# Transformer trunk of attention, gated convolution and retention layers

A Trainium2 kernel in Tile, and a series of changes to it. Each change is traced through the code, then its result is given.

The kernel turns every projection matrix into a list of pieces. For each piece, a slab loaded on the sync queue is split into a high part `wh` and a low part `wl`, and TensorE sums three products per operand pair into PSUM. All matmul chunks and many small steps share four "acc" banks, with two "s" and two "t" banks beside them. After each piece the main loop calls the piece's `after`, issues deferred work from `side` up to a cost budget, and then takes at most one closure each from `slow` and `rare`. In `layer_b` the deferred work holds the transposes, the 31 convolution taps per chunk, the layer-norm sums and the gating that feeds the output projection. `tc.manual_schedule()` keeps the issue order as written, and a tile takes its slot at its first write.

## The inputs

The reference program's inputs, by name, type and shape:

~~~text
x: float32 [1, 256, 2048]
positions: int32 [1, 256]
norm_w: float32 [4, 2048]
final_norm_w: float32 [2048]
a_w_in: float32 [2, 2048, 10240]
a_w_out: float32 [2, 1024, 2048]
b_w_in: float32 [1, 2048, 6144]
b_conv_w: float32 [1, 31, 2048]
b_conv_b: float32 [1, 2048]
b_ln_w: float32 [1, 2048]
b_ln_b: float32 [1, 2048]
b_w_out: float32 [1, 2048, 2048]
c_w_in: float32 [1, 2048, 12288]
c_w_out: float32 [1, 4096, 2048]
~~~

## The kernel

This version passes the check below. Parts that the changes do not touch are left out, as marked.

~~~python
import math
from collections import deque
from contextlib import ExitStack
import numpy as np
import concourse.bass as bass
from concourse import mybir
from concourse._compat import with_exitstack
F32 = mybir.dt.float32
F32R = mybir.dt.float32r
I32 = mybir.dt.int32
AF = mybir.ActivationFunctionType
OP = mybir.AluOpType
PSUM = bass.MemoryType.PSUM
D = 2048
S = 256
KT = D // 128
EPS = 1e-6
NEG = -1e30
A_GCOLS = 3072
A_QKV = 9216
TAPS = 31
BUD = 4.7
BUD2 = 5.5
LOV = 46
NARROW = 4
PAD = TAPS - 1
NH_C = 8
TWO_PI = 2.0 * math.pi
PI_LO = 3.1415925
CW1 = 6.28125
CW2 = float(np.float32(math.floor((TWO_PI - CW1) * 2.0 ** 17) / 2.0 ** 17))
CW3 = float(np.float32(TWO_PI - CW1 - CW2))
MAGIC = 12582912.0
class Piece:
    def __init__(self, src, kk, n, mm, after=None, before=None, lo="v", budget=3.0):
        self.src, self.kk, self.n = src, kk, n
        self.mm, self.after, self.before, self.lo, self.budget = mm, after, before, lo, budget
        self.prep = None
@with_exitstack
def tile_hybrid_trunk(ctx: ExitStack, tc, x, positions, norm_w, final_norm_w, a_w_in, a_w_out,
                      b_w_in, b_conv_w, b_conv_b, b_ln_w, b_ln_b, b_w_out, c_w_in, c_w_out,
                      ident_d, mask_d, decay_d, freq_d, out):
    nc = tc.nc
    T, V, A, G = nc.tensor, nc.vector, nc.scalar, nc.gpsimd
    glob = ctx.enter_context(tc.tile_pool(name="glob", bufs=1))
    wpool = ctx.enter_context(tc.tile_pool(name="w", bufs=3))
    psum = ctx.enter_context(tc.tile_pool(name="psum", bufs=1, space=PSUM))
    ctx.enter_context(tc.manual_schedule())
    def ps_acc():
        return psum.tile([128, 512], F32, name="ps_acc", tag="acc", bufs=4)
    def ps_s():
        return psum.tile([128, 512], F32, name="ps_s", tag="s", bufs=2)
    def ps_t():
        return psum.tile([128, 512], F32, name="ps_t", tag="t", bufs=2)
    ident = glob.tile([128, 128], F32, name="ident")
    ones = glob.tile([128, 128], F32, name="ones")
    eps = glob.tile([128, 1], F32, name="eps")
    masks = glob.tile([128, 768], F32, name="masks")
    nw = glob.tile([128, KT, 4], F32, name="nw")
    bw = glob.tile([128, KT, 34], F32, name="bw")
    ropeA = glob.tile([32, 2, S], F32, name="ropeA")
    ropeC = glob.tile([128, 2, S], F32, name="ropeC")
    rstd = glob.tile([128, S], F32, name="rstd")
    rstd_p = glob.tile([128, S], F32, name="rstd_p")
    rcol = glob.tile([128, 2], F32, name="rcol")
    ssq = glob.tile([128, 2, S], F32, name="ssq")
    freq = glob.tile([128, 4], F32, name="freq")
    X = [glob.tile([128, 2, S], F32, name=f"x{i}") for i in range(8)]
    XHL = [glob.tile([128, 2, 2, S], F32R, name=f"xhl{i}") for i in range(8)]
    side, slow, rare = deque(), deque(), deque()
    scope = {}
    def open_scope(name, ntmp=5):
        def f():
            scope["ntmp"] = ntmp
            flush()
            if "stack" in scope:
                scope["stack"].close()
            st = ExitStack()
            scope["stack"] = st
            scope["pool"] = st.enter_context(tc.tile_pool(name=name, bufs=1, reuse_waits="tile"))
        return f
    def lt(shape, dt, tag, bufs=1):
        return scope["pool"].tile(shape, dt, name=tag, tag=tag, bufs=bufs)
    def tmp(shape):
        return lt(shape, F32, "tmp", scope["ntmp"])
    def push(cost, fn, brk=False, front=False):
        (side.appendleft if front else side.append)((cost, fn, brk))
    def pop(budget, avail):
        done = False
        while side and avail > 0 and (side[0][0] <= budget or not done):
            c, fn, brk = side.popleft()
            fn()
            done = True
            budget -= c
            avail -= 1
            if brk:
                break
    def flush():
        while side or slow or rare:
            for q in (slow, rare):
                if q:
                    q.popleft()()
            if side:
                side.popleft()[1]()
    def mm_ws(np_, p, kts, hold, xs, nb=1):
        def f(wh, wl):
            if p == 0:
                hold["ps"] = [ps_acc() for _ in range(nb)]
            last = p == np_ - 1
            kk = len(kts)
            order = [(nt, i) for nt in range(2 * nb) for i in range(kk)]
            if hold.get("kouter") and p == 0:
                order = [(nt, i) for i in range(kk) for nt in range(2 * nb)]
            for nt, i in order:
                xh, xl = xs(kts[i])
                ps = hold["ps"][nt // 2][:, (nt % 2) * S:(nt % 2 + 1) * S]
                w_h = wh[:, i, nt * 128:(nt + 1) * 128]
                w_l = wl[:, i, nt * 128:(nt + 1) * 128]
                st = p == 0 and nt % 2 == 0 and i == 0
                T.matmul(ps, w_h, xh, start=st, stop=False, skip_group_check=True)
                T.matmul(ps, w_h, xl, start=False, stop=False, skip_group_check=True)
                T.matmul(ps, w_l, xh, start=False, stop=last and i == kk - 1, skip_group_check=True)
        return f
    def mm_xs2(np_, p, kts, hold, xs):
        def f(wh, wl):
            if p == 0:
                hold["ps"] = [ps_acc()]
            kk = len(kts)
            for t in range(2):
                for i in range(kk):
                    ps = hold["ps"][0][:, t * 256:(t + 1) * 256]
                    xh, xl = (v[:, t * 128:(t + 1) * 128] for v in xs(kts[i]))
                    T.matmul(ps, xh, wh[:, i, :], start=p == 0 and t == 0 and i == 0, stop=False,
                             skip_group_check=True)
                    T.matmul(ps, xh, wl[:, i, :], start=False, stop=False, skip_group_check=True)
                    T.matmul(ps, xl, wh[:, i, :], start=False, stop=p == np_ - 1 and i == kk - 1,
                             skip_group_check=True)
        return f
    def mm_xs(np_, p, kts, hold, xs):
        def f(wh, wl):
            if p == 0:
                hold["ps"] = [ps_acc(), ps_acc()]
            kk = len(kts)
            order = [(i, t) for i in range(kk) for t in range(2)]
            if p == np_ - 1:
                order = [(i, t) for t in range(2) for i in range(kk)]
            for i, t in order:
                ps = hold["ps"][t]
                xh, xl = (v[:, t * 128:(t + 1) * 128] for v in xs(kts[i]))
                T.matmul(ps, xh, wh[:, i, :], start=p == 0 and i == 0, stop=False)
                T.matmul(ps, xh, wl[:, i, :], start=False, stop=False)
                T.matmul(ps, xl, wh[:, i, :], start=False, stop=p == np_ - 1 and i == kk - 1)
        return f
    def x_of(kt):
        return XHL[kt // 2][:, kt % 2, 0], XHL[kt // 2][:, kt % 2, 1]
    pieces = []
    def wslab(w, kt0, kk, c0, n):
        return w[kt0 * 128:(kt0 + kk) * 128, c0:c0 + n].rearrange("(k p) n -> p k n", p=128)
    def chunk_ws(w, c0, nk, after, xs=x_of, kt0=0, before=None, lo=lambda p: "v", budget=3.0, hold=None,
                 mm=None):
        hold = {} if hold is None else hold
        mm = mm or mm_ws
        np_ = nk // 8
        for p in range(np_):
            kts = list(range(p * 8, p * 8 + 8))
            pieces.append(Piece(wslab(w, kt0 + p * 8, 8, c0, 256), 8, 256, mm(np_, p, kts, hold, xs),
                                after=(lambda: after(hold["ps"][0])) if p == np_ - 1 else None,
                                before=before if p == 0 else None, lo=lo(p), budget=budget))
    def group_ws(w, c0, nk, after, xs, before=None, budget=3.0, lo=lambda p: "v"):
        holds = [{}, {}]
        np_ = nk // 4
        for p in range(np_):
            kts = list(range(p * 4, p * 4 + 4))
            for e in range(2):
                def done(e=e):
                    for b in range(2):
                        after(c0 // 256 + 2 * e + b, holds[e]["ps"][b])
                pieces.append(Piece(wslab(w, p * 4, 4, c0 + e * 512, 512), 4, 512,
                                    mm_ws(np_, p, kts, holds[e], xs, nb=2),
                                    after=done if p == np_ - 1 else None,
                                    before=before if p == 0 and e == 0 else None, lo=lo(p), budget=budget))
    def defer_first(n0, s1, s2, last=1):
        pieces[n0 + last].prep = s1
        def f(after=pieces[n0 + last].after):
            s2()
            after()
        pieces[n0 + last].after = None
        pieces[n0 + last + 1].prep = f
    def chunk_xs(w, c0, nk, after, xs=x_of, before=None, lo=lambda p: "v", budget=3.0):
        hold = {}
        np_ = nk // 4
        for p in range(np_):
            kts = list(range(p * 4, p * 4 + 4))
            pieces.append(Piece(wslab(w, p * 4, 4, c0, 512), 4, 512, mm_xs(np_, p, kts, hold, xs),
                                after=(lambda: after(hold["ps"])) if p == np_ - 1 else None,
                                before=before if p == 0 else None, lo=lo(p), budget=budget))
    def row2(r):
        return r[:, None, :].to_broadcast([128, 2, S])
    def v3(ap):
        return ap.rearrange("p (n t) -> p n t", n=2)
    def norm_stats(perm_in, want_perm, want_col):
        def s1():
            ps = ps_t()
            for j in range(2):
                T.matmul(ps[:, 0:S], ones, ssq[:, j], start=j == 0, stop=j == 1)
            dst = rstd_p if perm_in else rstd
            A.activation(dst, ps[:, 0:S], AF.Sqrt, bias=eps)
            V.reciprocal(dst, dst)
            if want_perm and not perm_in:
                V.tensor_copy(rstd_p.rearrange("p (a b m) -> p a b m", a=4, b=4),
                              rstd.rearrange("p (m b a) -> p a b m", b=4, a=4))
        def s2():
            src = rstd_p if want_perm else rstd
            ps = ps_t()
            for t in range(2):
                T.transpose(ps[:, t * 128:(t + 1) * 128], src[:, t * 128:(t + 1) * 128], ident)
            V.tensor_copy(rcol, ps[:, 0:S].rearrange("p (t q) -> p t q", t=2)[:, :, 0])
        return s1, (s2 if want_col else None)
    def accum_ssq(c, sq):
        if c == 0:
            G.tensor_copy(ssq, sq)
        else:
            G.tensor_tensor(ssq, ssq, sq, op=OP.add)
    late = {}
    def new_x(c, ps, layer, perm):
        V.tensor_tensor(X[c], v3(ps), X[c], op=OP.add)
        if layer is None:
            return
        w = [nw[:, 2 * c + j, layer:layer + 1] for j in range(2)]
        hold = {}
        def hi():
            if perm:
                xw = hold["xw"] = tmp([128, 2, S])
                for j in range(2):
                    A.activation(xw[:, j].rearrange("p (a b m) -> p a b m", a=4, b=4),
                                 X[c][:, j].rearrange("p (m b a) -> p a b m", b=4, a=4), AF.Copy, scale=w[j])
                A.activation(XHL[c][:, :, 0], xw, AF.Copy)
            else:
                for j in range(2):
                    A.activation(XHL[c][:, j, 0], X[c][:, j], AF.Copy, scale=w[j])
            hold["sq"] = tmp([128, 2, S])
            A.activation(hold["sq"], X[c], AF.Square)
        def lo():
            if perm:
                V.tensor_tensor(XHL[c][:, :, 1], hold["xw"], XHL[c][:, :, 0].bitcast(F32), op=OP.subtract)
            else:
                for j in range(2):
                    V.scalar_tensor_tensor(XHL[c][:, j, 1], X[c][:, j], w[j], XHL[c][:, j, 0].bitcast(F32),
                                           op0=OP.mult, op1=OP.subtract)
            accum_ssq(c, hold["sq"])
        def both(prev):
            if prev:
                prev()
            hi()
        prev = late.pop("lo", None)
        if c < 7:
            late["lo"] = lo
            slow.append(lambda: both(prev))
        else:
            while slow:
                slow.popleft()()
            both(prev)
            lo()
    def rope_tables(dst, P, pos, f, sgn):
        a = tmp([128, S])[:P]
        n = tmp([128, S])[:P]
        V.tensor_scalar(a, pos, f, None, op0=OP.mult)
        V.tensor_scalar(n, a, 1.0 / TWO_PI, MAGIC, op0=OP.mult, op1=OP.add)
        V.tensor_scalar(n, n, MAGIC, None, op0=OP.subtract)
        for c in (CW1, CW2, CW3):
            V.scalar_tensor_tensor(a, n, -c, a, op0=OP.mult, op1=OP.add)
# ... lines 272 to 278 left out
    def load_pos(perm):
        pi = lt([128, S], I32, "tmp", scope["ntmp"])
        A.dma_start(pi, bass.AP(tensor=positions.tensor, offset=positions.offset, ap=[[0, 128], [1, S]]))
        pf = tmp([128, S])
        if perm:
            V.tensor_copy(pf.rearrange("p (a b m) -> p a b m", a=4, b=4),
                          pi.rearrange("p (m b a) -> p a b m", b=4, a=4))
        else:
            V.tensor_copy(pf, pi)
        return pf
    tc_open = []
    def layer_a(L, wi, wo, first, next_layer, final):
        st = {}
        VT, QK, ZT, OT = {}, {}, {}, {}
        def enter():
            open_scope("start" if first else f"a{L}", 7)()
            if first:
                start()
        def start():
# ... lines 298 to 317 left out
            B_ = {}
            def prep(c4):
# ... lines 320 to 326 left out
                for c in (2 * c4, 2 * c4 + 1):
# ... lines 328 to 331 left out
                    for j in range(2):
                        w = nw[:, 2 * c + j, L:L + 1]
                        V.scalar_tensor_tensor(XHL[c][:, j, 1], p3[:, j], w, XHL[c][:, j, 0].bitcast(F32),
                                               op0=OP.mult, op1=OP.subtract)
            def keep(c4):
                for c in (2 * c4, 2 * c4 + 1):
                    p3 = v3(B_[c])
                    sq = tmp([128, 2, S])
                    A.activation(sq, B_[c], AF.Square)
                    accum_ssq(c, sq)
                    for j in range(2):
                        V.tensor_copy(X[c][:, j].rearrange("p (m b a) -> p a b m", b=4, a=4),
                                      p3[:, j].rearrange("p (a b m) -> p a b m", a=4, b=4))
# ... lines 345 to 366 left out
        def params():
            pos, par = {}, []
            for h in range(2):
# ... lines 370 to 375 left out
                par.append(t)
            def turn(h):
                ps = ps_t()
                for i in range(8):
                    T.transpose(ps[:, i * 34:(i + 1) * 34], par[h][:, i * 128:(i + 1) * 128], ident[:34, :34])
                V.tensor_copy(bw[:, h * 8:(h + 1) * 8], ps[:, 0:272].rearrange("p (k c) -> p k c", c=34))
# ... lines 382 to 388 left out
        def after_v(g, half):
            def f(ps):
                v = lt([128, 2, 512], F32, "v", 7)
                VT[g, half] = v
                A.activation(v[:, 0], ps[0], AF.Copy, scale=rcol[:, 0:1])
                V.tensor_scalar(v[:, 1], ps[1], rcol[:, 1:2], None, op0=OP.mult)
            return f
        def after_qk(g, w, hp):
            def f(ps):
                q = lt([128, 2, S], F32, "qk", 8)
                QK[g, w, hp] = q
                V.tensor_tensor(q, v3(ps), row2(rstd_p), op=OP.mult)
                sw = tmp([128, 2, S])[:32]
                V.stream_shuffle(sw, q[:32], [(i + 16) % 32 for i in range(32)])
                G.tensor_tensor(q[:32], q[:32], ropeA[:, 0:1].to_broadcast([32, 2, S]), op=OP.mult)
                G.tensor_tensor(sw, sw, ropeA[:, 1:2].to_broadcast([32, 2, S]), op=OP.mult)
                G.tensor_tensor(q[:32], q[:32], sw, op=OP.add)
            return f
        def attention(hp):
            units = [(h, qt) for h in range(2) for qt in range(2)]
            U = {}
            scale = 128.0 ** -0.5
            def scores(u):
# ... lines 412 to 429 left out
                U[u] = p
            def turn(u):
                p = U[u]
                ps = ps_t()
                for b in range(4):
                    T.transpose(ps[:, b * 128:(b + 1) * 128], p[:, b * 128:(b + 1) * 128], ident)
                pt = tmp([128, 512])
                A.activation(pt, ps, AF.Copy)
                U[u] = pt
# ... lines 439 to 452 left out
            for n in range(7):
                def group(n=n):
                    if n >= 3:
                        values(units[n - 3])
                    if 2 <= n < 6:
                        turn(units[n - 2])
                    if n < 4:
                        scores(units[n])
                push(2.9, group, brk=True)
        def after_gate(hp):
            def f(ps):
                g = lt([128, 2, S], F32, "g", 3)
                V.tensor_tensor(g, v3(ps), row2(rstd_p), op=OP.mult)
                def z():
                    A.activation(g, g, AF.Silu)
                    zf = tmp([128, 2, S])
                    for h in range(2):
                        V.tensor_tensor(zf[:, h].rearrange("p (m b a) -> p a b m", b=4, a=4),
                                        OT[hp, "o"][:, h].rearrange("p (a b m) -> p a b m", a=4, b=4),
                                        g[:, h].rearrange("p (a b m) -> p a b m", a=4, b=4), op=OP.mult)
                    z_ = lt([128, 2, 2, S], F32R, "v", 7)
                    ZT[hp] = z_
                    A.activation(z_[:, :, 0], zf, AF.Copy)
                    V.tensor_tensor(z_[:, :, 1], zf, z_[:, :, 0].bitcast(F32), op=OP.subtract)
                push(1.5, z, front=hp < 3)
            return f
# ... lines 479 to 483 left out
        def qk(hp):
            for g in range(3):
                for w in range(2):
                    af = after_qk(g, w, hp)
                    if g == 2 and w == 1:
                        def af(ps, af=af):
                            af(ps)
                            attention(hp)
                    chunk_ws(wi, g * A_GCOLS + w * 1024 + hp * 256, KT, af)
        def gate(hp):
            chunk_ws(wi, A_QKV + hp * 256, KT, after_gate(hp), budget=4.6)
        for hp in range(4):
            qk(hp)
        for hp in range(4):
            gate(hp)
        def z_of(kt):
            return ZT[kt // 2][:, kt % 2, 0], ZT[kt // 2][:, kt % 2, 1]
        if not final:
            for c in range(8):
                chunk_ws(wo, c * 256, 8, lambda ps, c=c: new_x(c, ps, next_layer, False), xs=z_of,
                         before=flush if c == 0 else None, hold={"kouter": c == 0})
            return
        fin = {}
        def turn_x(c):
            def f():
                ps = ps_t()
                for j in range(2):
                    for t in range(2):
                        T.transpose(ps[:, (j * 2 + t) * 128:(j * 2 + t + 1) * 128],
                                    X[c][:, j, t * 128:(t + 1) * 128], ident)
                A.activation(X[c], ps, AF.Copy)
            return f
        def prep():
            for c in range(8):
                push(1.5, turn_x(c))
        pieces[n0].prep = prep
        def evict(c, t, ps):
            y = fin["y", c, t] = lt([128, 512], F32, "qk", 8)
            for e in range(2):
                V.tensor_tensor(y[:, e * 256:(e + 1) * 256].rearrange("p (j f) -> p j f", j=2),
                                ps[:, e * 256:(e + 1) * 256].rearrange("p (j f) -> p j f", j=2),
                                X[2 * c + e][:, :, t * 128:(t + 1) * 128], op=OP.add)
            A.activation(tmp([128, 512]), y, AF.Square, accum_out=fin["s"][:, t, c:c + 1])
            if c < 3:
                G.tensor_tensor(y, y, fin["fw", c // 2][:, c % 2], op=OP.mult)
        def finish(t):
            r = lt([128, 2], F32, "yr", 2)
            V.tensor_reduce(r[:, 0:1], fin["s"][:, t], mybir.AxisListType.X, OP.add)
            A.activation(r[:, 1:2], r[:, 0:1], AF.Sqrt, bias=eps, scale=1.0 / D)
            V.reciprocal(r[:, 1:2], r[:, 1:2])
            for c in (0, 2, 1, 3):
# ... lines 535 to 537 left out
                elif c == 0:
                    A.activation(y, y, AF.Copy, scale=r[:, 1:2])
                else:
                    V.tensor_scalar(y, y, r[:, 1:2], None, op0=OP.mult)
                nc.sync.dma_start(out[0, t * 128:(t + 1) * 128, c * 512:(c + 1) * 512], y)
        def after_out(c):
            def f(ps):
                for t in range(2):
                    evict(c, t, ps[t])
                    if c == 3:
                        finish(t)
            return f
        def enter_out():
            flush()
            fin["s"] = lt([128, 2, 4], F32, "ys")
            A.activation(lt([128, 1], F32, "warm"), eps, AF.Sqrt)
            for e in range(2):
                fw = fin["fw", e] = lt([128, 2, 512], F32, "v", 7)
                nc.sync.dma_start(fw, bass.AP(tensor=final_norm_w.tensor, offset=final_norm_w.offset + e * 1024,
                                              ap=[[0, 128], [1, 1024]]))
        for c in range(4):
            chunk_xs(wo, c * 512, 8, after_out(c), xs=z_of, before=enter_out if c == 0 else None)
    def layer_b(L, wi, wo, next_layer):
        CT, GT, ZT = {}, {}, {}
        ln = {}
        HEAD = 4
        def tok(ps, t):
            return ps[t] if isinstance(ps, list) else ps[:, t * 256:(t + 1) * 256]
        def turn(src, dst):
            ps = ps_acc()
            for j in range(2):
                for t in range(2):
                    T.transpose(ps[:, j * S + t * 128:j * S + (t + 1) * 128], src[:, t, j * 128:(j + 1) * 128], ident)
            A.activation(dst, v3(ps), AF.Copy)
        def after_glu(c, n):
            def f(ps):
                sg = lt([128, 2, 512], F32, "sg", 2)[:, :, :256 * n]
                for t in range(2):
                    A.activation(sg[:, t], tok(ps, t), AF.Sigmoid, scale=rcol[:, t:t + 1])
                ln["sg", c] = sg
            return f
        def after_val(c, n):
            def f(ps):
                sg = ln.pop(("sg", c))
                def m_():
                    for t in range(2):
                        V.scalar_tensor_tensor(sg[:, t], tok(ps, t), rcol[:, t:t + 1], sg[:, t],
                                               op0=OP.mult, op1=OP.mult)
                def t_(e):
                    u = lt([128, 2, PAD + S], F32, "u", 5)
                    G.memset(u[:, :, 0:PAD], 0.0)
                    turn(sg[:, :, e * 256:(e + 1) * 256], u[:, :, PAD:])
                    conv(c + e, u)
                if c == 0:
                    m_()
                else:
                    slow.append(m_)
                for e in range(n):
                    slow.append(lambda e=e: t_(e))
            return f
        def conv(c, u):
            ct = lt([128, 2, S], F32, "big", 18)
            CT[c] = ct
            st = {}
            def taps(k):
                def f():
                    if k == 0:
                        st["ps"] = [(ps_t if c % 2 else ps_s)() for _ in range(2)]
                    acc = [b[:, 0:S] for b in st["ps"]]
                    for j in range(2):
                        w = bw[:, 2 * c + j, k:k + 1]
                        src = u[:, j, k:k + S]
                        if k == 0:
                            A.activation(acc[j], src, AF.Identity, bias=bw[:, 2 * c + j, 31:32], scale=w)
                        else:
                            V.scalar_tensor_tensor(ct[:, j] if k == TAPS - 1 else acc[j], src, w, acc[j],
                                                   op0=OP.mult, op1=OP.add)
                return f
            for k in range(TAPS):
                push(0.78 if k else 0.1, taps(k))
                if k == 16 and c > 0:
                    push(0.0, lambda: rare.append(lambda: moments(c - 1)))
            if c == 7:
                layernorm()
        def add_to(key, src):
            if key in ln:
                G.tensor_tensor(ln[key], ln[key], src, op=OP.add)
            else:
                ln[key] = lt([128, 2, S], F32, key)
                G.tensor_copy(ln[key], src)
        D = {}
        def sq1(c, eng=None):
            D[c] = tmp([128, 2, S])
            (eng or G).tensor_tensor(D[c], CT[c], row2(ln["shift"]), op=OP.subtract)
        def sq2(c):
            A.activation(D[c], D[c], AF.Square)
        def sq3(c):
            add_to("lsq", D.pop(c))
        def moments(c):
            add_to("lsum", CT[c])
            if c == HEAD - 1:
                def mean():
                    ps = ps_acc()
                    for j in range(2):
                        T.matmul(ps[:, 0:S], ones, ln["lsum"][:, j], start=j == 0, stop=j == 1)
                    ln["shift"] = lt([128, S], F32, "shift")
                    A.activation(ln["shift"], ps[:, 0:S], AF.Copy, scale=8.0 / HEAD)
                rare.append(mean)
                for k in range(HEAD + 2):
                    def stage(k=k):
                        if k >= 2:
                            sq3(k - 2)
                        if 1 <= k <= HEAD:
                            sq2(k - 1)
                        if k < HEAD:
                            sq1(k)
                    rare.append(stage)
            elif c >= HEAD:
                for fn in (sq1, sq2, sq3):
                    rare.append(lambda fn=fn: fn(c))
        def layernorm():
            def st1():
                while rare:
                    rare.popleft()()
                sq1(7, V)
                sq2(7)
            def st2():
                ps = v3(ps_acc())
                for i, (key, last) in enumerate((("lsum", CT[7]), ("lsq", D[7]))):
                    ln["p" + key] = ps[:, i]
                    for n, src in enumerate((ln[key][:, 0], ln[key][:, 1], last[:, 0], last[:, 1])):
                        T.matmul(ps[:, i], ones, src, start=n + i == 0, stop=n == 3, skip_group_check=True)
            def st3():
                mu = ln["mu"] = lt([128, S], F32, "mu")
                A.activation(mu, ln["plsum"], AF.Copy)
                d = tmp([128, S])
                V.tensor_tensor(d, mu, ln["shift"], op=OP.subtract)
                V.tensor_tensor(d, d, d, op=OP.mult)
                r = ln["r"] = lt([128, S], F32, "lr")
                V.tensor_tensor(r, ln["plsq"], d, op=OP.subtract)
                V.tensor_scalar(r, r, 0.0, None, op0=OP.max)
                A.activation(r, r, AF.Sqrt, bias=eps)
                V.reciprocal(r, r)
            push(1.0, st1, brk=True)
            push(1.0, st2, brk=True)
            push(2.0, st3, brk=True)
            def n1(c):
                (V if c < 2 else G).tensor_tensor(CT[c], CT[c], row2(ln["mu"]), op=OP.subtract)
                V.tensor_tensor(CT[c], CT[c], row2(ln["r"]), op=OP.mult)
            def n2(c):
                for j in range(2):
                    kt = 2 * c + j
                    A.activation(CT[c][:, j], CT[c][:, j], AF.Silu, bias=bw[:, kt, 33:34],
                                 scale=bw[:, kt, 32:33])
            def n3(c):
                V.tensor_tensor(CT[c], CT[c], GT[c], op=OP.mult)
                zh, zl = (lt([128, 2, S], F32R, "big", 18) for _ in range(2))
                ZT[c] = (zh, zl)
                A.activation(zh, CT[c], AF.Copy)
            def n4(c):
                zh, zl = ZT[c]
                V.tensor_tensor(zl, CT[c], zh.bitcast(F32), op=OP.subtract)
            def group(n):
                def f():
                    if n >= 2:
                        n4(n - 2)
                    if 1 <= n < 9:
                        n3(n - 1)
                    if n < 8:
                        n1(n)
                        n2(n)
                    if n >= 2:
                        ln["z"] = n - 2
                return f
            for n in range(10):
                push(2.0, group(n))
        def after_gate(c):
            def f(ps):
                sg = lt([128, 2, 512], F32, "sg", 2)
                for t in range(2):
                    A.activation(sg[:, t], ps[t], AF.Silu, scale=rcol[:, t:t + 1])
                def t_(e):
                    GT[c + e] = lt([128, 2, S], F32, "big", 18)
                    turn(sg[:, :, e * 256:(e + 1) * 256], GT[c + e])
                for e in range(2):
                    slow.append(lambda e=e: t_(e))
            return f
        s1, s2 = norm_stats(False, False, True)
        n0 = len(pieces)
        def lo(p):
            return "g" if 6 <= len(pieces) - n0 < LOV else "v"
        for c in range(NARROW):
            chunk_ws(wi, 2048 + c * 256, KT, after_glu(c, 1), before=open_scope(f"b{L}") if c == 0 else None,
                     lo=lo, budget=BUD, mm=mm_xs2)
            chunk_ws(wi, c * 256, KT, after_val(c, 1), lo=lo, budget=BUD, mm=mm_xs2)
        defer_first(n0, s1, s2)
        for c in range(NARROW, 8, 2):
            chunk_xs(wi, 2048 + c * 256, KT, after_glu(c, 2), lo=lo, budget=BUD)
            chunk_xs(wi, c * 256, KT, after_val(c, 2), lo=lo, budget=BUD)
        for c in range(0, 8, 2):
            chunk_xs(wi, 4096 + c * 256, KT, after_gate(c), lo=lo, budget=BUD2)
        def z_of(kt):
            return ZT[kt // 2][0][:, kt % 2], ZT[kt // 2][1][:, kt % 2]
        def ready():
            while slow:
                slow.popleft()()
            while ln.get("z", -1) < 1:
                side.popleft()[1]()
        for g in range(2):
            group_ws(wo, g * 1024, KT, lambda c, ps: new_x(c, ps, next_layer, False), z_of,
                     before=ready if g == 0 else None, budget=5.0)
    def layer_c(L, wi, wo, next_layer):
        st, ZT = {}, {}
        def enter():
            open_scope(f"c{L}")()
            st["rope"] = lt([128, 2, S], F32, "rope")
        def fold():
            for i in range(2):
                V.tensor_tensor(st["rope"][:, i], ropeC[:, i], rstd, op=OP.mult)
        def after_qk(h, w):
            def f(ps):
                o = lt([128, 2, S], F32, "qk", 3)
                st[w, h] = o
                m1 = tmp([128, 2, S])
                m2 = tmp([128, 2, S])
                V.tensor_tensor(m1, v3(ps), st["rope"][:, 0:1].to_broadcast([128, 2, S]), op=OP.mult)
                V.tensor_tensor(m2, v3(ps), st["rope"][:, 1:2].to_broadcast([128, 2, S]), op=OP.mult)
                V.tensor_tensor(o[:, 0], m1[:, 0], m2[:, 1], op=OP.subtract)
                V.tensor_tensor(o[:, 1], m1[:, 1], m2[:, 0], op=OP.add)
                if w == 0:
                    dc = lt([128, 384], F32, "dec", 2)
                    A.dma_start(dc, decay_d[h])
                    st["d", h] = dc
            return f
        def split(x, shape, tag):
            hi, lo = lt(shape, F32R, tag + "h"), lt(shape, F32R, tag + "l")
            A.activation(hi, x, AF.Copy)
            V.tensor_tensor(lo, x, hi.bitcast(F32), op=OP.subtract)
            return hi, lo
        def after_v(h):
            def f(ps):
                v = lt([128, 2, 512], F32, "v")
                m = lt([128, 4], F32, "vm", 2)
                for t in range(2):
                    A.activation(v[:, t], ps[t], AF.Copy, scale=rcol[:, t:t + 1], accum_out=m[:, t:t + 1])
                V.tensor_scalar(m[:, 2:4], m[:, 0:2], 1.0 / 512, None, op0=OP.mult)
                for t in range(2):
                    V.tensor_scalar(v[:, t], v[:, t], m[:, 2 + t:3 + t], None, op0=OP.subtract)
                st["v", h] = v
                retention(h)
            return f
        def after_gate(h):
            def f(ps):
                g = st["g", h] = lt([128, 2, 512], F32, "g")
                for t in range(2):
                    A.activation(g[:, t], ps[t], AF.Silu, scale=rcol[:, t:t + 1])
                if h == 7:
                    gated(h)
            return f
        def retention(h):
            def r0():
                st["vs", h] = split(st.pop(("v", h)), [128, 2, 512], "v")
            def r1():
                q, k = st.pop((0, h)), st.pop((1, h))
                ps = ps_s()
                for d in range(2):
                    T.matmul(ps[:, 0:256], k[:, d, 0:128], q[:, d, :], start=d == 0, stop=d == 1,
                             skip_group_check=True)
                for d in range(2):
                    T.matmul(ps[:, 256:384], k[:, d, 128:256], q[:, d, 128:256], start=False, stop=d == 1,
                             skip_group_check=True)
                s_ = lt([128, 384], F32, "s")
                V.tensor_tensor(s_, ps[:, 0:384], st.pop(("d", h)), op=OP.mult)
                st["s", h] = split(s_, [128, 384], "s")
            def r2():
                (vh, vl), (sh, sl) = st.pop(("vs", h)), st.pop(("s", h))
                o = st["o", h] = [ps_t(), ps_t()]
                for t in range(2):
                    for j in range(t + 1):
                        c = j * 256 + (t - j) * 128
                        for n, (a, b) in enumerate(((sh, vh), (sh, vl), (sl, vh))):
                            T.matmul(o[t], a[:, c:c + 128], b[:, j], start=j == 0 and n == 0,
                                     stop=j == t and n == 2)
# ... lines 821 to 831 left out
            def r3():
                g, o, r = st["g", h], st.pop(("o", h)), st.pop(("r", h))
                for t in range(2):
                    V.scalar_tensor_tensor(g[:, t], o[t], r[:, 2 + t:3 + t], g[:, t], op0=OP.mult, op1=OP.mult)
            def r4():
                g = st.pop(("g", h))
                for half in range(2):
                    ps = ps_s()
                    for j in range(2):
                        for t in range(2):
                            c = half * 256 + j * 128
                            T.transpose(ps[:, j * S + t * 128:j * S + (t + 1) * 128], g[:, t, c:c + 128], ident)
                    z_ = ZT[2 * h + half] = lt([128, 2, 2, S], F32R, "z", 6)
                    A.activation(z_[:, :, 0], v3(ps), AF.Copy)
                    V.tensor_tensor(z_[:, :, 1], v3(ps), z_[:, :, 0].bitcast(F32), op=OP.subtract)
            push(2.5, r3, brk=True)
            push(2.5, r4, brk=True)
        s1, s2 = norm_stats(False, False, True)
        def head(h, before):
            chunk_ws(wi, h * 256, KT, after_qk(h, 0), before=before)
            chunk_ws(wi, 2048 + h * 256, KT, after_qk(h, 1))
            parts = [lambda: chunk_xs(wi, 8192 + h * 512, KT, after_gate(h)),
                     lambda: chunk_xs(wi, 4096 + h * 512, KT, after_v(h))]
            for f in parts if h < 7 else parts[::-1]:
                f()
        def outp(p):
            def z_of(kt):
                z = ZT[4 * p + kt // 2]
                return z[:, kt % 2, 0], z[:, kt % 2, 1]
            need = 4 * p + 3
            for c in range(8):
                nl = next_layer if p == 3 else None
                chunk_ws(wo, c * 256, 8, lambda ps, c=c, nl=nl: new_x(c, ps, nl, True), xs=z_of, kt0=8 * p,
                         before=(lambda: ensure(need)) if c == 0 else None, hold={"kouter": c == 0 and p == 3})
        def ensure(i):
            while i not in ZT:
                side.popleft()[1]()
# ... lines 869 to 879 left out
    N = len(pieces)
    raw, split = {}, {}
    def load(i):
        if i < N:
            p = pieces[i]
            raw[i] = wpool.tile([128, p.kk, p.n], F32, name="raw", tag="raw", bufs=3)
            nc.sync.dma_start(raw[i], p.src)
    def cut(i, parts=1):
        if i < N:
            p = pieces[i]
            wh = wpool.tile([128, p.kk, p.n], F32R, name="wh", tag="wh", bufs=3)
            wl = wpool.tile([128, p.kk, p.n], F32R, name="wl", tag="wl", bufs=3)
# ... lines 892 to 899 left out
    for i in range(N):
# ... lines 901 to 910 left out
        if p.prep:
            p.prep()
        avail, waiting = len(side), (len(slow), len(rare))
        if p.after:
            p.after()
        pop(p.budget, avail)
        for q, n in zip((slow, rare), waiting):
            if n and q:
                q.popleft()()
    flush()
    scope["stack"].close()
_INS = ["x", "positions", "norm_w", "final_norm_w", "a_w_in", "a_w_out", "b_w_in", "b_conv_w", "b_conv_b",
# ... lines 923 to 928 left out
    def band(window, dil):
        return (dist >= 0) & (dist <= window) & (dist % dil == 0)
# ... lines 931 to 943 left out
    def inv(rot, theta):
        e = -np.arange(0, rot, 2, dtype=np.float32) / np.float32(rot)
        return np.power(theta, e.astype(np.float64)).astype(np.float32)
# ... lines 947 to 953 left out
def kernel(**inputs):
# ... lines 955 to 959 left out
    for name, a in [(n, inputs[n]) for n in _INS] + list(_constants().items()):
        a = np.ascontiguousarray(a)
        arrays[f"in_{name}_dram"] = a
        args.append(nc.dram_tensor(f"in_{name}_dram", a.shape, mybir.dt.from_np(a.dtype), kind="ExternalInput").ap())
    args.append(nc.dram_tensor("out_0_dram", (1, S, D), F32, kind="ExternalOutput").ap())
# ... lines 965 to 969 left out
~~~

## The check

Each version is built for the chip and then run in the instruction-level simulator with its race detector on. The run must end, and the outputs must be finite and agree with the reference within bounds. A version can fail by a data race (a PSUM bank conflict among them), a semaphore race, a deadlock, NaN or inf, wrong values, a read of memory that it has not written, or a refusal by the build. The simulator fills memory that was never written with NaN and refuses most reads of bytes that still belong to an earlier tile. Tile gives a tile its slot at its first write; tiles of one tag take their slots in the order in which the code first writes them, while other ready work may be reordered; a deadlock over slots is found when the kernel is built.

## Change 1, to the kernel above

~~~diff
--- before.py
+++ after.py
@@ -739,8 +739,6 @@
         def z_of(kt):
             return ZT[kt // 2][0][:, kt % 2], ZT[kt // 2][1][:, kt % 2]
         def ready():
-            while slow:
-                slow.popleft()()
             while ln.get("z", -1) < 1:
                 side.popleft()[1]()
         for g in range(2):
~~~

The change removes from `ready` in `layer_b` the loop that empties `slow` before the first output-projection piece, so closures left there run later, one per piece. Two things are to be checked: whether `GT[6]` and `GT[7]` are assigned before `n3` reads them, and whether each remaining `turn` finds an "acc" bank that can be released without matmuls queued behind it while `group_ws` holds its banks.

`after_gate(6)` appends two `t_` closures at the last gate piece; `waiting` was read before `p.after()`, so neither runs there. That piece issues `group(0)` and `group(1)`, since `st1`, `st2` and `st3` each end a pop before it, and `ready` continues through `group(3)`. Budget 5.0 then fits two groups per piece. The first piece issues groups 4 and 5 and assigns `GT[6]`; the second issues 6 and 7 and assigns `GT[7]`; the third issues 8. `n3(6)` and `n3(7)` sit in groups 7 and 8, so both reads follow their assignments.

`group_ws` passes `nb=2`: its first two pieces take two "acc" banks each, all four of `bufs=4`. The `t_(1)` after the second piece calls `turn`, a fifth request.

Those four banks are read out only by `new_x`, after the `p == 3` pieces, which multiply `ZT[6]` and `ZT[7]`. `ZT[7]` needs `GT[7]`, and `GT[7]` is the copy of the transposes that wait for a bank. The circle closes, and the build deadlocks.

Verdict: it deadlocks.

Result: the version deadlocked.

~~~text
DeadlockException: Deadlock detected!
Tile ps_acc_8034 (needed by I-8035, InstMatmult from kernel.py::570) is waiting for a slot of tag 'acc' of pool 'psum' (bufs=4); all of that tag's slots are held by ps_acc_7878, ps_acc_7879, ps_acc_7959, ps_acc_7960.
Tile raw_8092 (needed by I-8093, InstDMACopy from kernel.py::884) is waiting for a slot of tag 'raw' (without tag= or offset=, a tile's tag is its name) of pool 'w' (bufs=3); all of that tag's slots are held by raw_7843, raw_7932, raw_8013.
If the tiles on a line above must be live at the same time, raise bufs= for their tag or give some of them another tag.
  line 963, in kernel: with _tile.TileContext(nc) as tc:
~~~

## Change 2, to the kernel above

~~~diff
--- before.py
+++ after.py
@@ -22,7 +22,6 @@
 BUD = 4.7
 BUD2 = 5.5
 LOV = 46
-NARROW = 4
 PAD = TAPS - 1
 NH_C = 8
 TWO_PI = 2.0 * math.pi
@@ -186,14 +185,14 @@
             after()
         pieces[n0 + last].after = None
         pieces[n0 + last + 1].prep = f
-    def chunk_xs(w, c0, nk, after, xs=x_of, before=None, lo=lambda p: "v", budget=3.0):
+    def chunk_xs(w, c0, nk, after, xs=x_of, before=None, budget=3.0):
         hold = {}
         np_ = nk // 4
         for p in range(np_):
             kts = list(range(p * 4, p * 4 + 4))
             pieces.append(Piece(wslab(w, p * 4, 4, c0, 512), 4, 512, mm_xs(np_, p, kts, hold, xs),
                                 after=(lambda: after(hold["ps"])) if p == np_ - 1 else None,
-                                before=before if p == 0 else None, lo=lo(p), budget=budget))
+                                before=before if p == 0 else None, budget=budget))
     def row2(r):
         return r[:, None, :].to_broadcast([128, 2, S])
     def v3(ap):
@@ -562,41 +561,40 @@
         ln = {}
         HEAD = 4
         def tok(ps, t):
-            return ps[t] if isinstance(ps, list) else ps[:, t * 256:(t + 1) * 256]
+            return ps[:, t * 256:(t + 1) * 256]
         def turn(src, dst):
             ps = ps_acc()
             for j in range(2):
                 for t in range(2):
                     T.transpose(ps[:, j * S + t * 128:j * S + (t + 1) * 128], src[:, t, j * 128:(j + 1) * 128], ident)
             A.activation(dst, v3(ps), AF.Copy)
-        def after_glu(c, n):
+        def after_glu(c):
             def f(ps):
-                sg = lt([128, 2, 512], F32, "sg", 2)[:, :, :256 * n]
+                sg = lt([128, 2, 256], F32, "sg", 2)
                 for t in range(2):
                     A.activation(sg[:, t], tok(ps, t), AF.Sigmoid, scale=rcol[:, t:t + 1])
                 ln["sg", c] = sg
             return f
-        def after_val(c, n):
+        def after_val(c):
             def f(ps):
                 sg = ln.pop(("sg", c))
                 def m_():
                     for t in range(2):
                         V.scalar_tensor_tensor(sg[:, t], tok(ps, t), rcol[:, t:t + 1], sg[:, t],
                                                op0=OP.mult, op1=OP.mult)
-                def t_(e):
-                    u = lt([128, 2, PAD + S], F32, "u", 5)
+                def t_():
+                    u = lt([128, 2, PAD + S], F32, "u", 4)
                     G.memset(u[:, :, 0:PAD], 0.0)
-                    turn(sg[:, :, e * 256:(e + 1) * 256], u[:, :, PAD:])
-                    conv(c + e, u)
+                    turn(sg, u[:, :, PAD:])
+                    conv(c, u)
                 if c == 0:
                     m_()
                 else:
                     slow.append(m_)
-                for e in range(n):
-                    slow.append(lambda e=e: t_(e))
+                slow.append(t_)
             return f
         def conv(c, u):
-            ct = lt([128, 2, S], F32, "big", 18)
+            ct = lt([128, 2, S], F32, "big", 19)
             CT[c] = ct
             st = {}
             def taps(k):
@@ -674,7 +672,7 @@
                 V.tensor_tensor(d, mu, ln["shift"], op=OP.subtract)
                 V.tensor_tensor(d, d, d, op=OP.mult)
                 r = ln["r"] = lt([128, S], F32, "lr")
-                V.tensor_tensor(r, ln["plsq"], d, op=OP.subtract)
+                V.tensor_tensor(r, ln["plsq"][:, 0:S], d, op=OP.subtract)
                 V.tensor_scalar(r, r, 0.0, None, op0=OP.max)
                 A.activation(r, r, AF.Sqrt, bias=eps)
                 V.reciprocal(r, r)
@@ -691,7 +689,7 @@
                                  scale=bw[:, kt, 32:33])
             def n3(c):
                 V.tensor_tensor(CT[c], CT[c], GT[c], op=OP.mult)
-                zh, zl = (lt([128, 2, S], F32R, "big", 18) for _ in range(2))
+                zh, zl = (lt([128, 2, S], F32R, "big", 19) for _ in range(2))
                 ZT[c] = (zh, zl)
                 A.activation(zh, CT[c], AF.Copy)
             def n4(c):
@@ -713,29 +711,25 @@
                 push(2.0, group(n))
         def after_gate(c):
             def f(ps):
-                sg = lt([128, 2, 512], F32, "sg", 2)
-                for t in range(2):
-                    A.activation(sg[:, t], ps[t], AF.Silu, scale=rcol[:, t:t + 1])
-                def t_(e):
-                    GT[c + e] = lt([128, 2, S], F32, "big", 18)
-                    turn(sg[:, :, e * 256:(e + 1) * 256], GT[c + e])
-                for e in range(2):
-                    slow.append(lambda e=e: t_(e))
+                sg = lt([128, 2, 256], F32, "sg", 2)
+                for t in range(2):
+                    A.activation(sg[:, t], tok(ps, t), AF.Silu, scale=rcol[:, t:t + 1])
+                def t_():
+                    GT[c] = lt([128, 2, S], F32, "big", 19)
+                    turn(sg, GT[c])
+                slow.append(t_)
             return f
         s1, s2 = norm_stats(False, False, True)
         n0 = len(pieces)
         def lo(p):
             return "g" if 6 <= len(pieces) - n0 < LOV else "v"
-        for c in range(NARROW):
-            chunk_ws(wi, 2048 + c * 256, KT, after_glu(c, 1), before=open_scope(f"b{L}") if c == 0 else None,
+        for c in range(8):
+            chunk_ws(wi, 2048 + c * 256, KT, after_glu(c), before=open_scope(f"b{L}") if c == 0 else None,
                      lo=lo, budget=BUD, mm=mm_xs2)
-            chunk_ws(wi, c * 256, KT, after_val(c, 1), lo=lo, budget=BUD, mm=mm_xs2)
+            chunk_ws(wi, c * 256, KT, after_val(c), lo=lo, budget=BUD, mm=mm_xs2)
         defer_first(n0, s1, s2)
-        for c in range(NARROW, 8, 2):
-            chunk_xs(wi, 2048 + c * 256, KT, after_glu(c, 2), lo=lo, budget=BUD)
-            chunk_xs(wi, c * 256, KT, after_val(c, 2), lo=lo, budget=BUD)
-        for c in range(0, 8, 2):
-            chunk_xs(wi, 4096 + c * 256, KT, after_gate(c), lo=lo, budget=BUD2)
+        for c in range(8):
+            chunk_ws(wi, 4096 + c * 256, KT, after_gate(c), lo=lo, budget=BUD2, mm=mm_xs2)
         def z_of(kt):
             return ZT[kt // 2][0][:, kt % 2], ZT[kt // 2][1][:, kt % 2]
         def ready():
~~~

The change makes every `layer_b` input chunk 256 columns wide through `mm_xs2`, halves the "sg" tiles, and sets "u" to four slots and "big" to nineteen. Two things are to be checked: whether at most four "u" tiles await their `conv` taps without a circular wait, and whether the "big" slots suffice, in first-write order, for `CT`, `GT` and the `zh`/`zl` pairs.

Count the layer's pieces from 0. Glu and val take two pieces each, so `t_` for channel chunk n runs after piece 4n+5, or piece 4 for n = 0. Budget 4.7 issues six taps per piece from piece 5. A "u" tile for n needs the slot of n-4. `conv(0)` is fully issued by piece 10, and the tile for n = 4 comes at piece 21. `conv(3)` ends with tap 124 at piece 25, and the tile for n = 7 comes at piece 33. Each reuse waits only on taps already issued, so no circle forms.

`CT` and `GT` make 16 "big" tiles. `n3(c)` reads `GT[c]` before it writes `zh`, and `n4(c)` writes `zl` as the last read of `CT[c]`. Each pair thus replaces two tiles, and 17 are live at most. The first nineteen tiles written are the 16, `zh` and `zl` of 0 and `zh` of 1 (`zh` of 0 comes before `GT[7]`), and they fill the nineteen slots. The next, `zl` of 1, follows `n3(0)` and `n4(0)`, which finished with `GT[0]` and `CT[0]`.

Verdict: it passes the check.

Result: the version passed the check.

## Change 3, on top of change 2

~~~diff
--- before.py
+++ after.py
@@ -635,12 +635,14 @@
             add_to("lsum", CT[c])
             if c == HEAD - 1:
                 def mean():
-                    ps = ps_acc()
+                    ps = ln["ps"] = ps_acc()
                     for j in range(2):
                         T.matmul(ps[:, 0:S], ones, ln["lsum"][:, j], start=j == 0, stop=j == 1)
+                def keep():
                     ln["shift"] = lt([128, S], F32, "shift")
-                    A.activation(ln["shift"], ps[:, 0:S], AF.Copy, scale=8.0 / HEAD)
+                    A.activation(ln["shift"], ln["ps"][:, 0:S], AF.Copy, scale=8.0 / HEAD)
                 rare.append(mean)
+                rare.append(keep)
                 for k in range(HEAD + 2):
                     def stage(k=k):
                         if k >= 2:
@@ -660,14 +662,13 @@
                 sq1(7, V)
                 sq2(7)
             def st2():
-                ps = v3(ps_acc())
-                for i, (key, last) in enumerate((("lsum", CT[7]), ("lsq", D[7]))):
-                    ln["p" + key] = ps[:, i]
+                for key, last in (("lsum", CT[7]), ("lsq", D[7])):
+                    ps = ln["p" + key] = ps_acc()
                     for n, src in enumerate((ln[key][:, 0], ln[key][:, 1], last[:, 0], last[:, 1])):
-                        T.matmul(ps[:, i], ones, src, start=n + i == 0, stop=n == 3, skip_group_check=True)
+                        T.matmul(ps[:, 0:S], ones, src, start=n == 0, stop=n == 3)
             def st3():
                 mu = ln["mu"] = lt([128, S], F32, "mu")
-                A.activation(mu, ln["plsum"], AF.Copy)
+                A.activation(mu, ln["plsum"][:, 0:S], AF.Copy)
                 d = tmp([128, S])
                 V.tensor_tensor(d, mu, ln["shift"], op=OP.subtract)
                 V.tensor_tensor(d, d, d, op=OP.mult)
~~~

The change splits `mean` into a matmul step and a later `keep` step that copies the result, and gives the two sums in `st2` an "acc" bank each. Two things are to be checked: whether the pieces and `turn` calls between `mean` and `keep` find free "acc" banks, and whether those between `st2` and `st3` do so with two banks held.

Count the layer's pieces from 0. By piece 27, 138 taps are issued, so tap 141, `k == 16` of `conv(4)`, falls in piece 28. `moments(3)` follows piece 29, `mean` piece 30 and `keep` piece 31. Pieces 30 and 31 are the val chunk for `c` = 7, with one bank from `mm_xs2`. No `turn` is issued between them: the one for `c` = 6 came after piece 29, and `after_val(7)` appends at piece 31 with `waiting` already read. Chunk, `ln["ps"]`, that `turn` and the preceding glu bank total four, and the last two already have their readers issued.

Gate chunk `c` takes pieces 32+2c and 33+2c. `st1` falls in piece 44, `st2` in 45 and `st3` in 46. At piece 45 `after_gate(6)` issues its Silu reads before `st2`, and its `t_` waits until after piece 46, behind `st3`. Between the two steps only gate 7 takes a bank: two sums plus one make three of `bufs=4`. `st3` then reads both sums through `[:, 0:S]`, and the `turn` comes after it.

Verdict: it passes the check.

Result: the version passed the check.

## Change 4, to the kernel above

~~~diff
--- before.py
+++ after.py
@@ -637,12 +637,14 @@
             add_to("lsum", CT[c])
             if c == HEAD - 1:
                 def mean():
-                    ps = ps_acc()
+                    ps = ln["ps"] = ps_acc()
                     for j in range(2):
                         T.matmul(ps[:, 0:S], ones, ln["lsum"][:, j], start=j == 0, stop=j == 1)
+                def keep():
                     ln["shift"] = lt([128, S], F32, "shift")
-                    A.activation(ln["shift"], ps[:, 0:S], AF.Copy, scale=8.0 / HEAD)
+                    A.activation(ln["shift"], ln["ps"][:, 0:S], AF.Copy, scale=8.0 / HEAD)
                 rare.append(mean)
+                rare.append(keep)
                 for k in range(HEAD + 2):
                     def stage(k=k):
                         if k >= 2:
@@ -662,19 +664,18 @@
                 sq1(7, V)
                 sq2(7)
             def st2():
-                ps = v3(ps_acc())
-                for i, (key, last) in enumerate((("lsum", CT[7]), ("lsq", D[7]))):
-                    ln["p" + key] = ps[:, i]
+                for key, last in (("lsum", CT[7]), ("lsq", D[7])):
+                    ps = ln["p" + key] = ps_acc()
                     for n, src in enumerate((ln[key][:, 0], ln[key][:, 1], last[:, 0], last[:, 1])):
-                        T.matmul(ps[:, i], ones, src, start=n + i == 0, stop=n == 3, skip_group_check=True)
+                        T.matmul(ps[:, 0:S], ones, src, start=n == 0, stop=n == 3)
             def st3():
                 mu = ln["mu"] = lt([128, S], F32, "mu")
-                A.activation(mu, ln["plsum"], AF.Copy)
+                A.activation(mu, ln["plsum"][:, 0:S], AF.Copy)
                 d = tmp([128, S])
                 V.tensor_tensor(d, mu, ln["shift"], op=OP.subtract)
                 V.tensor_tensor(d, d, d, op=OP.mult)
                 r = ln["r"] = lt([128, S], F32, "lr")
-                V.tensor_tensor(r, ln["plsq"], d, op=OP.subtract)
+                V.tensor_tensor(r, ln["plsq"][:, 0:S], d, op=OP.subtract)
                 V.tensor_scalar(r, r, 0.0, None, op0=OP.max)
                 A.activation(r, r, AF.Sqrt, bias=eps)
                 V.reciprocal(r, r)
~~~

The change moves the `shift` copy out of `mean` into a separate `rare` entry, `keep`, and has `st2` use two "acc" banks instead of one. Two things are to be checked: whether any `turn` issued between `st2` and `st3` can get an "acc" bank beside a two-bank gate chunk, and whether the 512-column chunks can proceed while `ln["ps"]` is held until `keep`.

Count the layer's pieces from 0. Gate chunk 4 ends at piece 43 and queues two `t_` closures, for pieces 44 and 45. Of 248 taps, 160 are issued by piece 31 and seven more in each piece to 43, which makes 244. Piece 44 issues the last four and `st1`, piece 45 `st2`, piece 46 `st3`. After piece 45, gate chunk 6 holds two "acc" banks and `st2` two more; `t_(1)` then calls `turn`, a fifth request on `bufs=4`.

The Trainium skill's page "PSUM — Partial Sum Buffer" says matmuls keep program order and ScalarE is strict FIFO; `tc.manual_schedule()` keeps the written order. Chunk 6's banks need the matmuls of piece 47, behind the waiting transposes. The `mu` copy stands behind the `turn` copy on ScalarE, and the read of `plsq` needs `d`, made from `mu`. All four banks wait on the transposes.

`mean` follows piece 30 and `keep` piece 31, inside one two-bank val chunk with no `turn` between: three banks, which holds. The build deadlocks at the `turn`.

Verdict: it deadlocks.

Result: the version deadlocked.

~~~text
DeadlockException: Deadlock detected!
Tile ps_acc_7770 (needed by I-7771, InstMatmult from kernel.py::570) is waiting for a slot of tag 'acc' of pool 'psum' (bufs=4); all of that tag's slots are held by ps_acc_7672, ps_acc_7673, ps_acc_7759, ps_acc_7764.
Tile raw_7804 (needed by I-7805, InstDMACopy from kernel.py::887) is waiting for a slot of tag 'raw' (without tag= or offset=, a tile's tag is its name) of pool 'w' (bufs=3); all of that tag's slots are held by raw_7651, raw_7702, raw_7757.
If the tiles on a line above must be live at the same time, raise bufs= for their tag or give some of them another tag.
  line 966, in kernel: with _tile.TileContext(nc) as tc:
~~~

## Change 5, to the kernel above

~~~diff
--- before.py
+++ after.py
@@ -22,7 +22,7 @@
 BUD = 4.7
 BUD2 = 5.5
 LOV = 46
-NARROW = 4
+NARROW = 6
 PAD = TAPS - 1
 NH_C = 8
 TWO_PI = 2.0 * math.pi
@@ -637,12 +637,14 @@
             add_to("lsum", CT[c])
             if c == HEAD - 1:
                 def mean():
-                    ps = ps_acc()
+                    ps = ln["ps"] = ps_acc()
                     for j in range(2):
                         T.matmul(ps[:, 0:S], ones, ln["lsum"][:, j], start=j == 0, stop=j == 1)
+                def keep():
                     ln["shift"] = lt([128, S], F32, "shift")
-                    A.activation(ln["shift"], ps[:, 0:S], AF.Copy, scale=8.0 / HEAD)
+                    A.activation(ln["shift"], ln["ps"][:, 0:S], AF.Copy, scale=8.0 / HEAD)
                 rare.append(mean)
+                rare.append(keep)
                 for k in range(HEAD + 2):
                     def stage(k=k):
                         if k >= 2:
@@ -662,19 +664,18 @@
                 sq1(7, V)
                 sq2(7)
             def st2():
-                ps = v3(ps_acc())
-                for i, (key, last) in enumerate((("lsum", CT[7]), ("lsq", D[7]))):
-                    ln["p" + key] = ps[:, i]
+                for key, last in (("lsum", CT[7]), ("lsq", D[7])):
+                    ps = ln["p" + key] = ps_acc()
                     for n, src in enumerate((ln[key][:, 0], ln[key][:, 1], last[:, 0], last[:, 1])):
-                        T.matmul(ps[:, i], ones, src, start=n + i == 0, stop=n == 3, skip_group_check=True)
+                        T.matmul(ps[:, 0:S], ones, src, start=n == 0, stop=n == 3)
             def st3():
                 mu = ln["mu"] = lt([128, S], F32, "mu")
-                A.activation(mu, ln["plsum"], AF.Copy)
+                A.activation(mu, ln["plsum"][:, 0:S], AF.Copy)
                 d = tmp([128, S])
                 V.tensor_tensor(d, mu, ln["shift"], op=OP.subtract)
                 V.tensor_tensor(d, d, d, op=OP.mult)
                 r = ln["r"] = lt([128, S], F32, "lr")
-                V.tensor_tensor(r, ln["plsq"], d, op=OP.subtract)
+                V.tensor_tensor(r, ln["plsq"][:, 0:S], d, op=OP.subtract)
                 V.tensor_scalar(r, r, 0.0, None, op0=OP.max)
                 A.activation(r, r, AF.Sqrt, bias=eps)
                 V.reciprocal(r, r)
~~~

The change raises `NARROW` to 6, splits `mean` into `mean` and `keep`, and gives each sum in `st2` its own "acc" bank. Two things are to be checked: whether the "acc" bank held from `mean` to `keep` leaves enough for the chunks and `turn` calls then issued, and whether a gate `turn` between `st2` and `st3` can get a bank without waiting on `st3`.

Count the layer's pieces from 0: 24 narrow, 8 wide, then gates from 32. By piece 27, 138 taps are issued, so tap 141, `k == 16` of `conv(4)`, falls in piece 28; `moments(3)` follows piece 29, `mean` 30 and `keep` 31. Pieces 28 to 31 are one val chunk with two banks, and `slow` runs nothing after 30 or 31. Two plus `ln["ps"]` is three, and `keep` precedes the gate chunk at 32. This place holds.

By piece 43, 246 of 248 taps are issued: 162 by piece 31 and twelve times seven. Piece 44 issues the last two and `st1`, piece 45 `st2`, piece 46 `st3`. `after_gate(4)` at piece 43 queued two `t_` closures, for 44 and 45. After piece 45, gate chunk 6 holds two "acc" banks and `st2` two; `t_(1)` asks for a fifth.

Under `tc.manual_schedule()` chunk 6's remaining matmuls stand behind those transposes on TensorE. On ScalarE the `mu` copy stands behind the `turn` copy, and reading `plsq` needs `mu` through `d`. No bank can leave: deadlock.

Verdict: it deadlocks.

Result: the version deadlocked.

~~~text
DeadlockException: Deadlock detected!
Tile ps_acc_7967 (needed by I-7968, InstMatmult from kernel.py::570) is waiting for a slot of tag 'acc' of pool 'psum' (bufs=4); all of that tag's slots are held by ps_acc_7873, ps_acc_7874, ps_acc_7956, ps_acc_7961.
Tile raw_8001 (needed by I-8002, InstDMACopy from kernel.py::887) is waiting for a slot of tag 'raw' (without tag= or offset=, a tile's tag is its name) of pool 'w' (bufs=3); all of that tag's slots are held by raw_7852, raw_7903, raw_7954.
If the tiles on a line above must be live at the same time, raise bufs= for their tag or give some of them another tag.
  line 966, in kernel: with _tile.TileContext(nc) as tc:
~~~
